# A change to a kernel

A Trainium2 kernel in raw Bass. Each change is traced through the code before it is run; then its result is given, and at the end why.

## The inputs

From the reference program:

~~~python
D_MODEL = 1024
BATCH = 1
SEQ = 512
DEPTH = 1
DEC_BATCH = 8
DEC_SEQ = 1
PAST_LEN = 4096
PAGE_SIZE = 128
D_CONV = D_MODEL
CONV_K = 31
GLA_HEADS = 4
GLA_DK = D_MODEL // 2
GLA_DV = D_MODEL
GLA_HK = GLA_DK // GLA_HEADS
GLA_HV = GLA_DV // GLA_HEADS
GLA_RANK = 16
GLA_TAU = 16.0
GLA_CHUNK = 64
D_FF = ((8 * D_MODEL // 3 + 255) // 256) * 256
N_ADA = 9
EPS = 1e-6
IN_SPLITS = (D_CONV, D_CONV, GLA_DK, GLA_DK, GLA_DV, GLA_DV, GLA_RANK, D_MODEL, D_MODEL)
N_IN = sum(IN_SPLITS)
kernel_name = 'hybrid_conformer_gla_decoder_step'
_drawn_inputs = setup_inputs
def setup_inputs(seed: int = 0) -> dict:
    key = jax.random.key(seed)
    ks = jax.random.split(key, 40)
    def nrm(k, shape, scale):
        return jax.random.normal(k, shape, dtype=jnp.float32) * scale
    def gain(k, shape):
        return 1.0 + nrm(k, shape, 0.02)
    L = DEPTH
    return {
        'x_prompt': nrm(ks[0], (BATCH, SEQ, D_MODEL), 1.0),
        'x_sample': nrm(ks[1], (DEC_BATCH, DEC_SEQ, D_MODEL), 1.0),
        'c_prompt': nrm(ks[2], (BATCH, D_MODEL), 1.0),
        'c_sample': nrm(ks[3], (DEC_BATCH, D_MODEL), 1.0),
        'state_conv': nrm(ks[4], (L, DEC_BATCH, CONV_K - 1, D_CONV), 0.5),
        'state_gla': nrm(ks[5], (L, DEC_BATCH, GLA_HEADS, GLA_HK, GLA_HV), 0.5),
        'w_ada': nrm(ks[6], (L, D_MODEL, N_ADA * D_MODEL), 0.5 * D_MODEL ** -0.5),
        'b_ada': nrm(ks[7], (L, N_ADA * D_MODEL), 0.01),
        'norm_ffn1': gain(ks[8], (L, D_MODEL)),
        'ffn1_gate': nrm(ks[9], (L, D_MODEL, D_FF), D_MODEL ** -0.5),
        'ffn1_up': nrm(ks[10], (L, D_MODEL, D_FF), D_MODEL ** -0.5),
        'ffn1_down': nrm(ks[11], (L, D_FF, D_MODEL), D_FF ** -0.5),
        'norm_mix': gain(ks[12], (L, D_MODEL)),
        'w_in': nrm(ks[13], (L, D_MODEL, N_IN), D_MODEL ** -0.5),
        'conv_w': nrm(ks[14], (L, CONV_K, D_CONV), CONV_K ** -0.5),
        'conv_b': nrm(ks[15], (L, D_CONV), 0.02),
        'conv_ln_g': gain(ks[16], (L, D_CONV)),
        'conv_ln_b': nrm(ks[17], (L, D_CONV), 0.02),
        'w_conv_out': nrm(ks[18], (L, D_CONV, D_MODEL), D_CONV ** -0.5),
        'w_alpha': nrm(ks[19], (L, GLA_RANK, GLA_DK), GLA_RANK ** -0.5),
        'b_alpha': nrm(ks[20], (L, GLA_DK), 0.1),
        'gla_norm': gain(ks[21], (L, GLA_DV)),
        'w_gla_out': nrm(ks[22], (L, GLA_DV, D_MODEL), GLA_DV ** -0.5),
        'w_out': nrm(ks[23], (L, D_MODEL, D_MODEL), D_MODEL ** -0.5),
        'norm_ffn2': gain(ks[24], (L, D_MODEL)),
        'ffn2_gate': nrm(ks[25], (L, D_MODEL, D_FF), D_MODEL ** -0.5),
        'ffn2_up': nrm(ks[26], (L, D_MODEL, D_FF), D_MODEL ** -0.5),
        'ffn2_down': nrm(ks[27], (L, D_FF, D_MODEL), D_FF ** -0.5),
        'norm_final': gain(ks[28], (D_MODEL,)),
        'w_ada_final': nrm(ks[29], (D_MODEL, 2 * D_MODEL), 0.5 * D_MODEL ** -0.5),
        'b_ada_final': nrm(ks[30], (2 * D_MODEL,), 0.01),
    }
def setup_inputs(seed=0):
    import zlib
    import numpy as np
    out = dict(_drawn_inputs(seed))
    spreads = {}
    factors = {'norm_ffn1': 8.0,
     'conv_b': 8.0,
     'conv_ln_g': 64.0,
     'conv_ln_b': 64.0,
     'gla_norm': 64.0,
     'norm_ffn2': 22.698,
     'norm_final': 7.582,
     'b_ada_final': 4.214}
    for name, (base, spread) in spreads.items():
        noise = np.random.default_rng([zlib.crc32(name.encode()), seed]).standard_normal(out[name].shape)
        drawn = base * np.exp(spread * noise) if base else spread * noise
        out[name] = __import__('jax').numpy.asarray(drawn.astype(out[name].dtype))
    for name, factor in factors.items():
        out[name] = (out[name] * factor).astype(out[name].dtype)
    return out
~~~

## The kernel

This version passes the check below. Parts that the changes do not touch are left out, as marked.

~~~python
from contextlib import ExitStack
import numpy as np
import concourse.bass as bass
from concourse import mybir
F32 = mybir.dt.float32
F32R = mybir.dt.float32r
BF16 = mybir.dt.bfloat16
U16 = mybir.dt.uint16
ALU = mybir.AluOpType
ACT = mybir.ActivationFunctionType
AX_X = mybir.AxisListType.X
P = 128
D = 1024
KT = D // P
NP = 512
NS = 8
N = NP + NS
HALF = N // 2
# ... lines 19 to 27 left out
EPS = 1e-6
# ... lines 29 to 32 left out
VECS = ["norm_ffn1", "norm_mix", "norm_ffn2", "norm_final", "conv_b", "conv_ln_g", "conv_ln_b",
        "gla_norm", "b_alpha"]
VROW = {name: 8 * j for j, name in enumerate(VECS)}
NVEC = 8 * 8 + 4
# ... lines 37 to 42 stand in the diff
NADA = 88
(SH1, SC1, GT1, SH2, SC2, GT2, SH3, SC3, GT3, SHF, SCF) = range(11)
class Lin:
    def __init__(self, base, per=0, i=None):
        self.base, self.per, self.i = base, per, i
    def __add__(self, k):
        return Lin(self.base + k, self.per, self.i)
    def half(self):
        return Lin(self.base // 2, self.per // 2, self.i)
    def value(self, mul=1, add=0):
        v = self.base * mul + add
        return v if self.i is None else self.i * (self.per * mul) + v
class Chain:
# ... lines 56 to 66 left out
    def wait(self, back=0):
        self.eng.wait_ge(self.sem, self.n.value(add=-back))
    def link(self, ins):
        self.mark(ins)
        self.wait()
# ... lines 72 to 77 left out
ADA_SLABS = NADA // 2
# ... lines 79 to 89 left out
def decoder_step(nc, a, o):
    at, UNITS = plan()
    A = {k: v for k, v in a.items()}
    with ExitStack() as ctx:
# ... lines 94 to 140 left out
        xtok, convs, vtok, ytok, o_lo = overlay(
            ("xtok", [P, 4, D], F32), ("convs", [P, 2 * D + KT * NS * TAPS], F32),
            ("vtok", [P, NC, D], F32), ("ytok", [P, 4, D], F32), ("o_lo", [P, KT, N], F32R))
        rows, wa1, o_hi, u = overlay(("rows", [P, 2 * D + 4 * P], F32), ("wa1", [P, 2, KT, 256], F32R),
# ... lines 145 to 150 left out
        sg = sb("sg", [P, 4, N])
        mod = sb("mod", [P, NADA, 10])
        vt = sb("vt", [P, NVEC + NADA])
# ... lines 154 to 156 left out
        ones = sb("ones", [P, P])
# ... lines 158 to 166 left out
        vs, km = x_rows[:, 0:D], x_rows[:, D:2 * D].rearrange("p (b n) -> p b n", b=NS)
        x_rows_d = nc.dram_tensor("x_rows_d", [NS, 4 * N], F32, kind="Internal").ap()
        ysrow = d[0:NS, 0:2, :].rearrange("p a n -> p (a n)")[:, 0:D]
# ... lines 170 to 183 left out
        pu = [ctx.enter_context(nc.psum_tensor(f"pu{p}", [P, 2, 512], F32)) for p in range(2)]
        pg = ctx.enter_context(nc.psum_tensor("pg", [P, 4, 512], F32))
# ... lines 186 to 200 left out
        s_sq, s_sqf, s_ss = sem("square_ready"), sem("square_added"), sem("sums_in_psum")
        s_root, s_rstd, s_xn = sem("root_ready"), sem("rstd_ready"), sem("x_times_rstd")
# ... lines 203 to 239 left out
        def halves(v):
            return v.rearrange("p (e n) -> p e n", e=2)
        @block.sync
        def _(sp):
# ... lines 244 to 246 left out
            def load(n, slot, src, k=KT):
                if n.i is not None or n.base >= 4:
                    sp.wait_ge(s_lo, n.value(add=-2))
                    sp.sem_inc(s_free, 1)
                sp.dma_start(raw[:, slot, 0:k, :], src).then_inc(s_raw[slot], 16)
# ... lines 252 to 288 left out
        def _(pool):
            def ada_load(m, w, c):
                if m.i is not None or m.base >= ADA0:
                    pool.wait_ge(s_wal, m.value(add=-1))
                    pool.sem_inc(s_afree, 1)
# ... lines 294 to 299 left out
            nc.gpsimd.memset(ones[:], 1.0).then_inc(s_const, 1)
# ... lines 301 to 309 left out
            nc.gpsimd.memset(eps[:], EPS).then_inc(s_const, 1)
# ... lines 311 to 342 left out
            for g in range(2):
                pool.dma_start(convs[0:120, g * D:(g + 1) * D], rows_st[g]).then_inc(s_ld["st"], 16)
# ... lines 345 to 352 left out
            pool.dma_start(o["conv_p"][0, 0], flat(sg[:])[0:TAPS - 1, 0:D]).then_inc(s_cst, 16)
            pool.dma_start(o["conv_s"][0, :, TAPS - 2, :], flat(sg[:])[TAPS - 1:TAPS - 1 + NS, 0:D]
# ... lines 355 to 378 left out
        def _(pe):
            mm = nc.tensor.matmul
            def weights_and_psum(n, p):
                pe.wait_ge(s_lo, n.value(add=1))
                if n.i is not None or n.base >= 2:
                    pe.wait_ge(s_evac[p], n.half().value())
            def unit(n, p, hi, lo, k_tiles=KT, ready=None, done=1):
                weights_and_psum(n, p)
                for k in range(k_tiles):
                    if ready is not None:
# ... lines 389 to 393 left out
                    for j, (w, m) in enumerate(((w_hi, hi), (w_hi, lo), (w_lo, hi))):
                        for e in range(2):
                            last = mm(pu[p][:, e, 0:HALF], w[p][:, k, :], m[:, k, e * HALF:(e + 1) * HALF],
                                      start=(k == 0 and j == 0), stop=(k == k_tiles - 1 and j == 2))
                last.then_inc(s_done, done)
            def unit_pair(n, hi, lo, s, v):
                for p in range(2):
                    weights_and_psum(n + p, p)
                for k in range(KT):
                    pe.wait_ge(s, v + k + 1)
                    for p in range(2):
                        for j, (w, m) in enumerate(((w_hi, hi), (w_hi, lo), (w_lo, hi))):
                            for e in range(2):
                                last = mm(pu[p][:, e, 0:HALF], w[p][:, k, :], m[:, k, e * HALF:(e + 1) * HALF],
# ... lines 408 to 410 left out
            def ada(m):
                slot = m.base % 2
                if m.i is not None or m.base >= 2:
                    pe.wait_ge(s_ar, m.value(add=-1))
                pe.wait_ge(s_wal, m.value(1, 1))
                for k in range(KT):
                    for j in range(2):
                        last = mm(pg[0:20, 2 + slot, 0:256], c_hl[:, k, :], wa[slot][:, j, k, :],
                                  start=(k == 0 and j == 0), stop=(k == KT - 1 and j == 1))
                last.then_inc(s_ad, 1)
            def ada_transpose(m):
                slot = m.base % 2
                if m.i is not None or m.base >= 2:
                    pe.wait_ge(s_mod, m.value(add=-1))
                pe.wait_ge(s_ar, m.value(1, 1))
                for e in range(2):
# ... lines 427 to 440 stand in the diff
                last = nc.tensor.transpose(pg[:, 0, 10 * t:10 * t + 9], crow[:, t * P:(t + 1) * P], ident[0:9, 0:9])
            last.then_inc(s_tp, 1)
# ... lines 443 to 445 left out
            nc.tensor.transpose(pg[:, 1, 0:NVEC], vrow, ident[0:NVEC, 0:NVEC])
            nc.tensor.transpose(pg[:, 1, NVEC:NVEC + NADA], brow, ident[0:NADA, 0:NADA])
# ... lines 448 to 475 left out
            pe.wait_ge(s_rstd, 1)
# ... lines 477 to 484 left out
            def ffn(which):
# ... lines 486 to 488 left out
                for g in range(3):
                    n0 = at[f"up{which}_{g}"]
                    for i, k in bodies(pe, GROUPS[g] // 2, g == 0):
                        if g == 0 and i is None:
                            unit_pair(Lin(n0), h_hi, h_lo, s_h, (which - 1) * 3 * KT)
                        for c in range(4):
                            if g or i is not None or c >= 2:
# ... lines 496 to 506 left out
            def state_transposes(t0):
                pe.wait_ge(s_ld["st"], 32)
                pe.wait_ge(s_rstd, 2)
# ... lines 510 to 513 left out
            def transpose_state(t):
                for g in range(2):
                    last = nc.tensor.transpose(pg[:, t % 4, g * 120:(g + 1) * 120],
                                               convs[0:120, g * D + t * P:g * D + (t + 1) * P], ident[0:120, 0:120])
                last.then_inc(s_cvt, 1)
            for i, k in bodies(pe, 4, 1):
                if i is None:
                    unit_pair(Lin(at["conv"]), h_hi, h_lo, s_h, KT)
                for c in range(4):
                    if i is not None or c >= 2:
                        unit(Lin(at["conv"] + 4 * k + c, 4, i), c % 2, h_hi, h_lo)
                    if i is None and c >= 2:
# ... lines 526 to 536 left out
            def logits(h):
# ... lines 538 to 544 left out
                for e in range(2):
                    last = mm(pg[:, b + e, 0:HALF], walpha[:, h * DK:(h + 1) * DK],
                              alr[:, e * HALF:(e + 1) * HALF], start=True, stop=True)
                last.then_inc(s_lg, 1)
            for i, k in bodies(pe, 2, 1):
                for c in range(4):
                    unit(Lin(at["qk"] + 4 * k + c, 4, i), c % 2, h_hi, h_lo)
                    if i is None and c == 0:
                        u_tails()
                    if i is None and c in (1, 2):
# ... lines 555 to 557 left out
            def v_transposes(i, k, e):
                for p in range(2):
                    pe.wait_ge(s_evac[p], Lin(at["v"] + 4 * k + 2 * e, 4, i).half().value(add=1))
                if i is not None or e:
                    pe.wait_ge(s_v, Lin(2 * k + e, 2, i).value())
                for t in range(2):
                    for c in range(NC):
                        q = c * DV + t * P
                        nc.tensor.transpose(pg[:, q // 512, q % 512:q % 512 + P],
                                            sg[:, 2 * e + t, c * CH:(c + 1) * CH], ident[:])
# ... lines 568 to 588 left out
            def chunk_states(h):
                pe.wait_ge(s_kr, h.value(2, 2))
                pe.wait_ge(s_gk, h.value(1, 1))
                for c in range(NC):
                    last = mm(pg[:, 2 + c // 2, (c % 2) * DV:(c % 2 + 1) * DV], KTK[:, c, :], VH[:, c, :],
# ... lines 594 to 601 left out
            def sample_outer(h, r):
                for b in range(4):
                    last = mm(pg[:, 2 + b // 2, (b % 2) * DV:(b % 2 + 1) * DV], km[:, 4 * r + b, :],
                              vs[:, bass.ds(h.value(DV), DV)], start=True, stop=True)
                last.then_inc(s_ko, 1)
            def sample_o(h):
                pe.wait_ge(s_sn, h.value(8, 8))
                q = tile(qk, h.value(2))
                for t in range(2):
                    for b in range(NS):
                        last = mm(pg[:, 2, t * NS + b:t * NS + b + 1], ST[:, b, t * P:(t + 1) * P],
                                  q[:, NP + b:NP + b + 1], start=True, stop=True)
                last.then_inc(s_o, 1)
            def prompt_o(h):
                pe.wait_ge(s_gp, h.value(8, 8))
                pe.wait_ge(s_oe, h.value(2, 1))
                for t in range(2):
                    for c in range(NC):
                        cs, ts = slice(c * CH, (c + 1) * CH), slice(t * P, (t + 1) * P)
                        last = mm(pg[:, 2 + t, cs], VH[:, c, ts], SC[:, cs], start=True, stop=(c == 0))
                        if c:
                            last = mm(pg[:, 2 + t, cs], SB[:, c - 1, ts], QS[:, cs], start=False, stop=True)
# ... lines 624 to 652 left out
            sums(sg[:, 2, :]).then_inc(s_ss, 1)
            norm_sums(2)
            def o_sums(h):
                pe.wait_ge(s_osq, h + 1)
                pe.wait_ge(s_rstd, 3)
                if h >= 2:
                    pe.wait_ge(s_or, h - 1)
                for e in range(2):
                    for t in range(2):
                        last = mm(pg[:, 2 * (h % 2) + e, 0:HALF], ones[:],
                                  work_t[:, 2 * h + t, e * HALF:(e + 1) * HALF], start=(t == 0), stop=(t == 1))
                last.then_inc(s_os, 1)
            for i, k in bodies(pe, 2, 1):
                for c in range(4):
                    if i is None and c in (0, 2):
# ... lines 668 to 691 left out
        def _(act):
            af = nc.scalar.activation
            chain = Chain(act, s_ac)
# ... lines 695 to 702 left out
            def ada_split(m):
                if m.i is not None or m.base >= 2:
                    act.wait_ge(s_ad, m.value(add=-1))
                src, s_loaded, v = ada_slot(m)
                act.wait_ge(s_loaded, v)
                nc.scalar.copy(wa[m.base % 2][:, 0], src).then_inc(s_wah, 1)
            def ada_rows(m):
                slot = m.base % 2
                if m.i is not None or m.base >= 2:
# ... lines 712 to 714 left out
            def psum(p):
                return pu[p][:, :, 0:HALF]
            def square(q, t, src, s=None, v=0):
                if t.i is not None or t.base >= 2:
                    act.wait_ge(s_sqf, t.value(add=KT * q - 1))
# ... lines 720 to 729 stand in the diff
                    full = sg[:, t % 2, 0:NP]
                    af(full, full, ACT.Identity, bias=mod[:, 8 * sh + t, 0:1], scale=mod[:, 8 * sc + t, 0:1]
                       ).then_inc(s_hf, 1)
# ... lines 733 to 740 left out
            for name in VECS:
                v = A[name] if name == "norm_final" else A[name][0]
                r = v.shape[0] // P
                act.dma_start(vrow[VROW[name]:VROW[name] + r, :], v.rearrange("(r n) -> r n", n=P)
# ... lines 745 to 751 left out
            act.wait_ge(s_td, 1)
            act.wait_ge(s_tp, 1)
            af(c_f[:, :, 0:9], pg[:, 0, 0:80].rearrange("p (t n) -> p t n", n=10)[:, :, 0:9], ACT.Silu
# ... lines 755 to 760 stand in the diff
            act.wait_ge(s_tp, 2 + KT)
            act.wait_ge(s_te, 1 + KT)
            act.wait_ge(s_td, 1 + KT)
            ada_split(Lin(1))
            ada_rows(Lin(0))
            ada_split(Lin(2))
            for t in range(KT):
# ... lines 768 to 774 stand in the diff
                    ada_split(Lin(m + 2))
                if m >= ADA0 - 2:
                    split_hi(Lin(m - (ADA0 - 2)), m % 2, 0)
# ... lines 778 to 780 left out
            def ffn(which):
# ... lines 782 to 786 left out
                for g in range(3):
                    n0 = at[f"up{which}_{g}"]
                    a0 = (which - 1) * (FF // P) + sum(GROUPS[:g])
                    for i, k0 in bodies(act, GROUPS[g] // 2, n0 == 0):
                        for c in range(4):
# ... lines 792 to 794 left out
                            if c < 2:
                                act.wait_ge(s_a, hidden(HIDDEN0))
                                af(halves(sg[:, c, :]), psum(c), ACT.Silu).then_inc(s_evac[c], 1)
                            else:
                                act.wait_ge(s_evac[c % 2], n.half().value(1, 1))
                                nc.scalar.copy(tile(f_hi, Lin(2 * k0 + c - 2, 2, i).value()), sg[:, c - 2, :]
                                               ).then_inc(s_ahi, 1)
# ... lines 802 to 807 stand in the diff
                            square((1, 4)[which - 1], Lin(c), x, s_x, (2, 6)[which - 1] * KT)
                    else:
                        with act.Fori(0, 2) as i:
                            for c in range(4):
# ... lines 812 to 818 stand in the diff
                    n = Lin(n0 + c, per, i)
                    step(n)
                    if c < 2:
                        if i is not None:
                            act.wait_ge(s_evac[c], n.half().value())
                        af(halves(sg[:, c, :]), psum(c), ACT.Sigmoid).then_inc(s_evac[c], 1)
                    elif i is None:
# ... lines 826 to 835 left out
            for e in (1, 0):
                nc.scalar.copy(alr[:, e * HALF:(e + 1) * HALF], pu[0][0:RANK, e, 0:HALF]).then_inc(s_evac[e], 2)
            for c in range(2):
                act.wait_ge(s_raw[1], Lin(n).half().half().value(16, 16))
                act.sem_inc(s_hi, 1)
# ... lines 841 to 843 left out
            def z_out(h):
                act.wait_ge(s_lg, h + 1)
                b = 2 * (h % 2)
                af(halves(lb[:, h, :]), pg[:, b:b + 2, 0:HALF], ACT.Identity,
                   bias=vt[:, VROW["b_alpha"] + h:VROW["b_alpha"] + h + 1]).then_inc(s_z, 1)
            def log1p(heads):
                for h in heads:
                    act.wait_ge(s_az, h + 1)
                    w = sg[:, 2 + h % 2, :]
                    chain.mark(af(w, w, ACT.Exp, scale=-1.0))
                chain.wait()
                for h in heads:
                    w = sg[:, 2 + h % 2, :]
                    af(w, w, ACT.Ln, bias=ones[:, 0:1]).then_inc(s_l, 1)
            for i, k in bodies(act, 2, 1):
                for c in range(4):
                    step(Lin(at["qk"] + 4 * k + c, 4, i))
                    af(halves(tile(qk, Lin(2 * c + k, 1, i).value())), psum(c % 2), ACT.Copy,
                       scale=DK ** -0.5 if i is None else 1.0).then_inc(s_evac[c % 2], 1)
                    if i is None:
                        if c == 0:
                            act.wait_ge(s_ct, 1)
                            nc.scalar.copy(flat(sg[:])[0:38, 0:D].rearrange("p (e n) -> p e n", e=2), pg[0:38, 0:2, :]
# ... lines 867 to 876 left out
            with act.Fori(0, 2) as i:
                for c in range(4):
                    step(Lin(at["v"] + c, 4, i))
                    nc.scalar.copy(halves(sg[:, c, :]), psum(c % 2)).then_inc(s_evac[c % 2], 1)
# ... lines 881 to 887 left out
            def gate(i, c):
# ... lines 889 to 893 left out
                t = af(halves(sg[:, j, :]), psum(p), ACT.Tanh, scale=0.5)
                t.then_inc(s_gt if c < 4 else s_evac[p], 1)
                act.wait_ge(s_evac[p], n.half().value(1, 1))
                act.dma_start(gates_d[c // 4][bass.ds(i * 4 + j, 1)].rearrange("o p n -> (o p) n"), sg[:, j, :]
                              ).then_inc(s_gsp[j], 16)
# ... lines 899 to 904 stand in the diff
                    for s in range(6):
                        gate(i, 6 * hh + s)
                        if s == 0:
# ... lines 908 to 928 left out
                                           ).then_inc(s_oe, 1)
                            act.wait_ge(s_o, h.value(2, 2))
                            nc.scalar.copy(dst[:, :, 0:NP], pg[:, 2:4, :]).then_inc(s_oe, 1)
# ... lines 932 to 948 stand in the diff
                    act.wait_ge(s_os, j + 1)
                    af(halves(lb[:, j, :]), pg[:, b:b + 2, 0:HALF], ACT.Ln, scale=1 / DV, bias=eps[:]).then_inc(s_ol, 1)
                act.wait_ge(s_ol, h + 2)
                af(lb[:, h:h + 2, :], lb[:, h:h + 2, :], ACT.Exp, scale=-0.5).then_inc(s_om, 1)
            o_roots(0)
            for i, k in bodies(act, 2, 1):
                if i is None:
# ... lines 956 to 958 left out
                for c in range(4):
                    t = Lin(4 * k + c, 4, i)
                    if i is not None:
# ... lines 962 to 966 left out
            with act.Fori(0, 2) as i:
                for c in range(4):
                    step(Lin(at["ygla"] + c, 4, i))
                    act.wait_ge(s_mf, i * 4 + (c + 1))
                    nc.scalar.copy(tile(h_hi, i * 4 + c), sg[:, c % 2, :]).then_inc(s_mh, 1)
            for i, k in bodies(act, 2, 1):
# ... lines 973 to 982 stand in the diff
                   scale=mod[:, 8 * SCF + t, 0:1]).then_inc(s_yn, 1)
            act.wait_ge(s_yt, 1)
            nc.scalar.copy(ysrow.rearrange("p (e n) -> p e n", e=2), pu[0][0:NS, :, :]).then_inc(s_yse, 1)
        @block.vector
        def _(dve):
            V = nc.vector
            chain = Chain(dve, s_dv)
# ... lines 990 to 1000 left out
            def psum(p):
                return pu[p][:, :, 0:HALF]
            def part(j):
                return mod[:, 8 * j:8 * j + 8, :]
            def vec(r):
                return vt[:, r:r + KT].unsqueeze(2).to_broadcast([P, KT, 10])
# ... lines 1007 to 1011 left out
            def ada_out(m):
                dve.wait_ge(s_at, m.value(1, 1))
                bias = vt[:, bass.ds(m.value(2, NVEC), 2)].unsqueeze(2).to_broadcast([P, 2, 10])
# ... lines 1015 to 1017 left out
            def scale_of(j, gain):
                dve.wait_ge(s_mod, 4 * j + 4)
                chain.link(V.scalar_tensor_tensor(part(j), part(j), 1.0, vec(VROW[gain]), ALU.add, ALU.mult))
            def gate_of(j):
                dve.wait_ge(s_mod, 4 * j + 4)
                chain.link(V.tensor_scalar(part(j), part(j), 0.5, None, ALU.mult))
            def add_square(q, t):
                dve.wait_ge(s_sq, t.value(add=KT * q + 1))
                if t.i is None and t.base == 0:
                    V.tensor_copy(sg[:, 2, :], sg[:, 0, :]).then_inc(s_sqf, 1)
# ... lines 1028 to 1033 stand in the diff
                chain.link(V.scalar_tensor_tensor(halves(w), ps, n * EPS, halves(w), ALU.add, ALU.mult))
                chain.link(V.tensor_scalar(w, w, -0.5 / n, 1.5, ALU.mult, ALU.add))
# ... lines 1036 to 1042 stand in the diff
                dve.wait_ge(s_rstd, j + 1)
                def samples():
                    rs = sg[:, 3, NP:N].unsqueeze(1).to_broadcast([P, KT, NS])
                    chain.link(V.tensor_tensor(hs[:], x[:, :, NP:N], rs, ALU.mult))
                    chain.link(V.tensor_tensor(hs[:], hs[:], part(sc)[:, :, 1:9], ALU.mult))
                    if final:
                        V.tensor_tensor(x[:, :, NP:N], hs[:], part(sh)[:, :, 1:9], ALU.add).then_inc(s_ys, 1)
                    else:
                        chain.link(V.tensor_tensor(hs[:], hs[:], part(sh)[:, :, 1:9], ALU.add))
                        chain.link(V.tensor_copy(h_hi[:, :, NP:N], hs[:]))
                        V.tensor_tensor(h_lo[:, :, NP:N], hs[:], h_hi[:, :, NP:N].bitcast(F32), ALU.subtract)
                def normed(t):
# ... lines 1055 to 1058 left out
                    V.tensor_tensor(sg[:, t % 2, 0:NP], x[:, t, 0:NP], sg[:, 3, 0:NP], ALU.mult).then_inc(s_xn, 1)
# ... lines 1060 to 1064 left out
                for t in range(KT):
# ... lines 1066 to 1071 left out
                    if not final:
                        dve.wait_ge(s_hh, KT * j + t + 1)
                        V.tensor_tensor(h_lo[:, t, 0:NP], sg[:, t % 2, 0:NP], h_hi[:, t, 0:NP].bitcast(F32),
                                        ALU.subtract).then_inc(s_h, 1)
            def residual(n, m, gt):
                p = n.base % 2
                g = lambda a, b: flat(mod[:, bass.ds(m + 8 * gt, 1), a:b])
                ps = pu[p]
                V.scalar_tensor_tensor(tile(x, m, 0, HALF), ps[:, 0, 0:HALF], g(0, 1), tile(x, m, 0, HALF),
                                       ALU.mult, ALU.add)
                V.scalar_tensor_tensor(tile(x, m, HALF, NP), ps[:, 1, 0:NP - HALF], g(0, 1), tile(x, m, HALF, NP),
                                       ALU.mult, ALU.add)
                V.tensor_tensor(t8[:, p, :], ps[:, 1, NP - HALF:HALF], g(1, 9), ALU.mult).then_inc(s_evac[p], 1)
                dve.wait_ge(s_evac[p], n.half().value(1, 1))
                V.tensor_tensor(tile(x, m, NP, N), tile(x, m, NP, N), t8[:, p, :], ALU.add).then_inc(s_x, 1)
            V.memset(c_f[:], 0.0).then_inc(s_cf, 1)
# ... lines 1088 to 1094 stand in the diff
            ada_split(Lin(0))
# ... lines 1096 to 1105 stand in the diff
                if 2 <= m < ADA0 - 2:
                    ada_split(Lin(m + 2))
                ada_out(Lin(m))
# ... lines 1109 to 1114 left out
            def ffn(which, gt):
# ... lines 1116 to 1121 left out
                for g in range(3):
                    n0 = at[f"up{which}_{g}"]
                    a1 = a0 + sum(GROUPS[:g])
                    for i, k0 in bodies(dve, GROUPS[g] // 2, n0 == 0):
                        for c in range(4):
                            n = Lin(n0 + 4 * k0 + c, 4, i)
                            step(n)
                            if c >= 2:
                                p = c % 2
                                s = sg[:, p, :]
                                dve.wait_ge(s_evac[p], (n + (-2)).half().value(1, 1))
                                V.tensor_tensor(halves(s), halves(s), psum(p), ALU.mult).then_inc(s_evac[p], 1)
# ... lines 1134 to 1141 left out
                    if g == 2:
                        q = (1, 4)[which - 1]
                        for c in range(8):
                            step(Lin(n0 + c), n0 + c + 2 < UNITS)
                            residual(Lin(n0 + c), c, gt)
# ... lines 1147 to 1153 stand in the diff
                                n = Lin(n0 + c, 4, i)
                                step(n)
                                residual(n, i * 4 + c, gt)
# ... lines 1157 to 1161 left out
            chain.link(V.memset(u[:, :, 0:TAPS - 1], 0.0))
            V.memset(SC, 0.0)
            def conv_first(pair):
                for t in (2 * pair, 2 * pair + 1):
                    conv.mark(V.tensor_scalar(d[:, t, 0:NP], u[:, t, 0:NP], cw[:, t:t + 1],
                                              vt[:, VROW["conv_b"] + t:VROW["conv_b"] + t + 1], ALU.mult, ALU.add))
            def conv_taps(pair, tap, count):
                for s in range(count):
                    for t in (2 * pair, 2 * pair + 1):
                        conv.wait(back=1)
                        conv.mark(V.scalar_tensor_tensor(
                            d[:, t, 0:NP], flat(u[:, t:t + 1, bass.ds(tap + s, NP)]),
                            cw[:, bass.ds((tap + s) * KT + t, 1)], d[:, t, 0:NP], ALU.mult, ALU.add))
            def conv_units(i, n0, per, t0, taps=False):
                for c in range(4):
                    n = Lin(n0 + c, per, i)
                    step(n)
                    if c >= 2:
                        p = c % 2
                        dve.wait_ge(s_evac[p], (n + (-2)).half().value(1, 1))
                        V.tensor_tensor(halves(tile(u, t0 + p, TAPS - 1, UP)), halves(sg[:, p, :]), psum(p),
                                        ALU.mult).then_inc(s_evac[p], 1)
# ... lines 1184 to 1194 left out
            for c in range(2):
                dve.wait_ge(s_raw[1], Lin(n).half().half().value(16, 16))
                dve.wait_ge(s_hi, n + 3 + c)
                dve.sem_inc(s_lo, 1)
            for c in range(2, 4):
                step(Lin(n + c))
            def sample_conv():
# ... lines 1202 to 1204 left out
                chain.link(V.tensor_copy(sT[:, :, :, TAPS - 1], u[:, :, UP - NS:UP]))
                taps = cw[:].rearrange("p (j t) -> p t j", t=KT)
                for t in range(KT):
                    chain.mark(V.tensor_tensor(sT[:, t], sT[:, t], taps[:, t:t + 1, :].to_broadcast([P, NS, TAPS]),
                                               ALU.mult))
                chain.wait()
                for t in range(KT):
                    chain.mark(V.tensor_reduce(d[:, t, NP:N], sT[:, t], AX_X, ALU.add))
                chain.wait()
                V.tensor_tensor(d[:, :, NP:N], d[:, :, NP:N],
                                vt[:, VROW["conv_b"]:VROW["conv_b"] + KT].unsqueeze(2).to_broadcast([P, KT, NS]),
                                ALU.add).then_inc(s_cvs, 1)
            def abs_z(h):
                dve.wait_ge(s_z, h + 1)
                z = lb[:, h, :]
                V.scalar_tensor_tensor(sg[:, 2 + h % 2, :], z, -1.0, z, ALU.mult, ALU.max).then_inc(s_az, 1)
            def decay(h):
                z = lb[:, h, :]
                dve.wait_ge(s_l, h + 1)
                chain.link(V.scalar_tensor_tensor(z, z, 0.0, sg[:, 2 + h % 2, :], ALU.min, ALU.subtract))
                for c in range(NC):
                    v = lb[:, h, c * CH:(c + 1) * CH]
                    last = V.tensor_tensor_scan(v, ones[:], v, 0.0, ALU.mult, ALU.add)
# ... lines 1228 to 1265 left out
            def mix(h, l):
# ... lines 1267 to 1273 left out
                V.tensor_tensor(m[:, :, 1, :], e[:, :, 1, :], q[:, :, 1, :], ALU.mult)
                V.tensor_tensor(m[:, :, 0, :], e[:, :, 0, :], k[:, :, 0, :], ALU.mult).then_inc(s_gm, 1)
            def merge(h, l):
                if l:
                    dve.wait_ge(s_gp, h.value(8, l))
                    dve.sem_inc(s_merge, 1)
# ... lines 1280 to 1282 left out
            def sample_states(h, r):
                dve.wait_ge(s_ko, h.value(2, r + 1))
                for b in range(4):
                    j = 4 * r + b
                    V.scalar_tensor_tensor(ST[:, j, :], ST[:, j, :], EB[:, NP + j:NP + j + 1],
                                           pg[:, 2 + b // 2, (b % 2) * DV:(b % 2 + 1) * DV],
                                           ALU.mult, ALU.add).then_inc(s_sn, 1)
            with dve.Fori(0, 2) as i:
                conv.loop(i, 46)
                chain.loop(i, 5)
                for hh in range(2):
                    h = Lin(hh, 2, i)
                    for s in range(6):
# ... lines 1296 to 1298 left out
                        if c < 4:
                            dve.wait_ge(s_gt, i * 4 + (c + 1))
                            V.scalar_tensor_tensor(halves(sg[:, c, :]), halves(sg[:, c, :]), 1.0, psum(c % 2),
                                                   ALU.add, ALU.mult).then_inc(s_evac[c % 2], 1)
                        if s == 0:
# ... lines 1304 to 1309 left out
                            V.tensor_tensor(M_[:, 0, 0:NP], E_[:, 0, :], tile(qk, h.value(2, 1), 0, NP),
                                            ALU.mult).then_inc(s_gm, 1)
                            diff(h, 0)
                            diff(h, 1)
                        if s == 1:
                            dve.wait_ge(s_kt, h.value(1, 1))
                            V.tensor_tensor(QS, EB[:, 0:NP], tile(qk, h.value(2), 0, NP), ALU.mult).then_inc(s_gm, 1)
# ... lines 1317 to 1321 left out
                            V.tensor_tensor(km, ks8[:].unsqueeze(1).to_broadcast([NS, NS, DK]),
                                            ident[0:NS, 0:NS].unsqueeze(2).to_broadcast([NS, NS, DK]),
                                            ALU.mult).then_inc(s_km, 1)
                        if s == 2:
# ... lines 1326 to 1328 left out
                            for k in range(1, NC):
                                dve.wait_ge(s_S, h.value(4, k))
                                V.scalar_tensor_tensor(SB[:, k, :], SB[:, k - 1, :], EB[:, k * CH + CH - 1:(k + 1) * CH],
                                                       pg[:, 2 + k // 2, (k % 2) * DV:(k % 2 + 1) * DV],
                                                       ALU.mult, ALU.add).then_inc(s_S, 1)
# ... lines 1334 to 1346 left out
                        if s == 4:
# ... lines 1348 to 1351 left out
                            V.tensor_scalar(M_[:, 1, 0:NP], tile(qk, h.value(2, 1), 0, NP), 1.0, None, ALU.mult
                                            ).then_inc(s_gm, 1)
                            merge(h, 5)
                        if s == 5:
                            dve.wait_ge(s_gg, h.value(8, 8))
                            dve.sem_inc(s_merge, 1)
# ... lines 1358 to 1362 left out
                        if c == 11:
                            for t in range(5):
                                chain.link(V.tensor_tensor(lb[:, 0, :], (d if t == 0 else lb)[:, 0, :],
                                                           d[:, t + 1, :], ALU.add))
            conv.end(2)
            chain.end(2)
# ... lines 1369 to 1371 left out
            V.tensor_tensor(sg[:, 2, :], lb[:, 0, :], d[:, 6, :], ALU.add).then_inc(s_ln, 1)
            dve.wait_ge(s_ln, 1)
            V.tensor_tensor(sg[:, 2, :], sg[:, 2, :], d[:, 7, :], ALU.add).then_inc(s_ln, 1)
            dve.wait_ge(s_ss, 3)
            chain.link(V.tensor_scalar(halves(sg[:, 3, :]), pg[:, 0:2, 0:HALF], 1 / D, None, ALU.mult))
            def centered(t):
                V.tensor_tensor(d[:, t, :], d[:, t, :], sg[:, 3, :], ALU.subtract).then_inc(s_cen, 1)
            def scaled(t):
                V.tensor_tensor(d[:, t, :], d[:, t, :], sg[:, 3, :], ALU.mult).then_inc(s_xn, 1)
            centered(0)
            centered(1)
# ... lines 1383 to 1389 stand in the diff
            scaled(1)
            for t in range(KT):
                if t + 2 < KT:
# ... lines 1393 to 1395 left out
            def o_rstd(h):
# ... lines 1397 to 1399 left out
                refine(lb[:, h, :], pg[:, 2 * (h % 2):2 * (h % 2) + 2, 0:HALF], DV).then_inc(s_or, 1)
            def yconv_unit(t):
                step(t + at["yconv"])
                m = halves(tile(work_t, t.value(add=KT)))
                V.scalar_tensor_tensor(m, m, 1.0, psum(t.base % 2), ALU.add, ALU.mult).then_inc(s_evac[t.base % 2], 1)
            o_rstd(0)
            o_rstd(1)
            gn = vt[:, VROW["gla_norm"]:VROW["gla_norm"] + KT]
            chain.link(V.tensor_scalar(gn, gn, 0.5, None, ALU.mult))
            dve.wait_ge(s_gr["gc"], 16)
            for i, k in bodies(dve, 2, 1):
                if i is None:
# ... lines 1412 to 1417 left out
                for c in range(4):
                    t = Lin(4 * k + c, 4, i)
                    if i is not None:
# ... lines 1421 to 1424 left out
                    V.tensor_tensor(ot, ot, tile(lb, Lin(2 * k + c // 2, 2, i).value()), ALU.mult).then_inc(s_ox, 1)
                    dve.wait_ge(s_ox, t.value(add=1))
                    V.scalar_tensor_tensor(ot, ot, vt[:, bass.ds(t.value(add=VROW["gla_norm"]), 1)],
                                           tile(d, t.value()), ALU.mult, ALU.mult).then_inc(s_of, 1)
# ... lines 1429 to 1432 left out
            with dve.Fori(0, 2) as i:
                for c in range(4):
# ... lines 1435 to 1437 left out
                    s = sg[:, c % 2, :]
                    V.scalar_tensor_tensor(halves(s), halves(tile(work_t, t)), 1.0, psum(c % 2),
                                           ALU.add, ALU.mult).then_inc(s_evac[c % 2], 1)
# ... lines 1441 to 1445 left out
            for i, k in bodies(dve, 2, 1):
                for c in range(4):
                    n = Lin(at["out"] + 4 * k + c, 4, i)
                    step(n)
# ... lines 1450 to 1456 stand in the diff
            scale_of(SCF, "norm_final")
            modulate(4, SCF, SHF, final=True)
_INS = ["x_prompt", "x_sample", "c_prompt", "c_sample", "state_conv", "state_gla", "w_ada", "b_ada", "norm_ffn1",
        "ffn1_gate", "ffn1_up", "ffn1_down", "norm_mix", "w_in", "conv_w", "conv_b", "conv_ln_g", "conv_ln_b",
        "w_conv_out", "w_alpha", "b_alpha", "gla_norm", "w_gla_out", "w_out", "norm_ffn2", "ffn2_gate", "ffn2_up",
        "ffn2_down", "norm_final", "w_ada_final", "b_ada_final"]
_OUTS = {"y_prompt": (1, NP, D), "y_sample": (NS, 1, D), "conv_p": (1, 1, TAPS - 1, D),
         "gla_p": (1, 1, HEADS, DK, DV), "conv_s": (1, NS, TAPS - 1, D), "gla_s": (1, NS, HEADS, DK, DV)}
# ... lines 1465 to 1474 left out
~~~

## The check

Each version is built for the chip and then run in the instruction-level simulator with its race detector on. The run must end, and the outputs must be finite and agree with the reference within bounds. A version can fail by a data race, a semaphore race, a deadlock, NaN or inf, wrong values, a read of memory that it has not written, or a refusal by the build. The simulator fills memory that was never written with NaN and refuses most reads of bytes that still belong to an earlier tile.

## Change 1, to the kernel above

~~~diff
--- before.py
+++ after.py
@@ -37,6 +37,7 @@
 TAPS_AT = [1, 2, 1, 1, 2, 0, 1, 2, 1, 2, 2, 0]
 TAPS2_AT = [0, 0, 1, 1, 1, 2, 0, 0, 1, 1, 1, 0]
 HIDDEN0 = 2
+LN_EXP, SILU, SIGMOID, EXP_TANH = "natural_log_exp_and_others", "silu_and_others", "sigmoid_and_others", "exp_and_others"
 CONSTS = 30
 CONSTS_START = 3
 CONSTS_SMALL = 7
@@ -427,14 +428,16 @@
                     last = mm(pg[:, slot, 10 * e:10 * e + 10], rows_a[:, slot, e * P:(e + 1) * P], sel[:],
                               start=True, stop=True)
                 last.then_inc(s_at, 1)
-            def sums(src, b=0):
+            def sums(src, start=True, stop=True):
                 for e in range(2):
-                    last = mm(pg[:, b + e, 0:HALF], ones[:], src[:, e * HALF:(e + 1) * HALF],
-                              start=True, stop=True)
+                    last = mm(pg[:, e, 0:HALF], ones[:], src[:, e * HALF:(e + 1) * HALF],
+                              start=start, stop=stop)
                 return last
             def norm_sums(q):
-                pe.wait_ge(s_sqf, KT * (q + 1))
-                sums(sg[:, 2, :]).then_inc(s_ss, 1)
+                pe.wait_ge(s_sqf, KT * (q + 1) - 1)
+                sums(sg[:, 2, :], stop=False)
+                pe.wait_ge(s_sq, KT * (q + 1))
+                sums(sg[:, 1, :], start=False).then_inc(s_ss, 1)
             pe.wait_ge(s_const, CONSTS_START)
             pe.wait_ge(s_ld["c"], 32)
             for t in range(KT):
@@ -720,10 +723,12 @@
                 if s is not None:
                     act.wait_ge(s, t.value(add=v + 1))
                 af(sg[:, t.base % 2, :], tile(src, t.value()), ACT.Square).then_inc(s_sq, 1)
-            def rstd(ss):
+            def rstd(ss, then):
                 act.wait_ge(s_ss, ss)
                 chain.link(af(halves(sg[:, 3, :]), pg[:, 0:2, 0:HALF], ACT.Ln, scale=1 / D, bias=eps[:]))
                 af(sg[:, 3, :], sg[:, 3, :], ACT.Exp, scale=-0.5).then_inc(s_root, 1)
+                if then is not None:
+                    act.preload_act_table_set(then)
             def modulate(j, sc, sh):
                 for t in range(KT):
                     act.wait_ge(s_xn, KT * j + t + 1)
@@ -755,6 +760,7 @@
                ).then_inc(s_te, 1)
             act.wait_ge(s_te, 1)
             nc.scalar.copy(c_hl[:, :, 0:10], c_f[:]).then_inc(s_c, 1)
+            act.preload_act_table_set(LN_EXP)
             for t in range(KT):
                 act.wait_ge(s_tp, 3 + t)
                 nc.scalar.copy(x[:, t, 0:NP], pg[:, 2 + t % 2, :]).then_inc(s_te, 1)
@@ -768,7 +774,7 @@
                 square(0, Lin(t), x)
             ada_rows(Lin(1))
             ada_split(Lin(3))
-            rstd(1)
+            rstd(1, SILU)
             for m in range(2, ADA0):
                 ada_rows(Lin(m))
                 if m + 2 < ADA0:
@@ -802,6 +808,7 @@
                             ada_part(c, ADA_UP[g] + 2 * k0, i)
                     n0 = at[f"down{which}_{g}"]
                     if g == 2:
+                        act.preload_act_table_set(LN_EXP)
                         for c in range(8):
                             step(Lin(n0 + c), n0 + c + 2 < UNITS)
                             ada_part(c, ADA_DOWN[g], None, last=c // 4 == 1)
@@ -812,7 +819,7 @@
                                 step(Lin(n0 + c, 4, i))
                                 ada_part(c, ADA_DOWN[g], i)
             ffn(1)
-            rstd(2)
+            rstd(2, SIGMOID)
             modulate(1, SC2, SH2)
             def conv_units(i, n0, per):
                 for c in range(4):
@@ -899,6 +906,7 @@
             def exp(h, l):
                 act.wait_ge(s_gd, h.value(8, l + 2))
                 af(E_[:, l % 2, :], E_[:, l % 2, :], ACT.Exp, scale=1 / 16).then_inc(s_ge, 1)
+            act.preload_act_table_set(EXP_TANH)
             with act.Fori(0, 2) as i:
                 for hh in range(2):
                     h = Lin(hh, 2, i)
@@ -932,17 +940,19 @@
                 for j in range(4):
                     act.wait_ge(s_gsp[j], i * 48 + 48)
             act.wait_ge(s_oe, 2 * HEADS)
+            act.preload_act_table_set(LN_EXP)
             for h in range(HEADS):
                 af(work_t[:, 2 * h:2 * h + 2, :], qk[:, 2 * h:2 * h + 2, :], ACT.Square).then_inc(s_osq, 1)
             for t in range(KT):
                 square(2, Lin(t), d, s_cen)
-            rstd(4)
+            rstd(4, SILU)
             for t in range(KT):
                 act.wait_ge(s_xn, 2 * KT + t + 1)
                 af(d[:, t, :], d[:, t, :], ACT.Silu, scale=vt[:, VROW["conv_ln_g"] + t:VROW["conv_ln_g"] + t + 1],
                    bias=vt[:, VROW["conv_ln_b"] + t:VROW["conv_ln_b"] + t + 1]).then_inc(s_hf, 1)
                 act.wait_ge(s_hf, 2 * KT + t + 1)
                 nc.scalar.copy(h_hi[:, t, :], d[:, t, :]).then_inc(s_hh, 1)
+            act.preload_act_table_set(LN_EXP)
             def o_roots(h):
                 for j in (h, h + 1):
                     b = 2 * (j % 2)
@@ -973,10 +983,10 @@
                 for c in range(4):
                     step(Lin(at["out"] + 4 * k + c, 4, i))
                     square(3, Lin(4 * k + c, 4, i), x, s_x, 3 * KT)
-            rstd(5)
+            rstd(5, SILU)
             modulate(3, SC3, SH3)
             ffn(2)
-            rstd(6)
+            rstd(6, None)
             for t in range(KT):
                 act.wait_ge(s_xn, 4 * KT + t + 1)
                 af(x[:, t, 0:NP], sg[:, t % 2, 0:NP], ACT.Identity, bias=mod[:, 8 * SHF + t, 0:1],
@@ -1028,6 +1038,14 @@
                 else:
                     dve.wait_ge(s_sqf, t.value(add=KT * q))
                     V.tensor_tensor(sg[:, 2, :], sg[:, 2, :], sg[:, t.base % 2, :], ALU.add).then_inc(s_sqf, 1)
+            def last_square(q):
+                dve.wait_ge(s_sqf, KT * (q + 1) - 1)
+                dve.sem_inc(s_sqf, 1)
+            def refine_d(r, ps):
+                w = sg[:, 2, :]
+                chain.link(V.scalar_tensor_tensor(halves(w), ps, D * EPS, halves(r), ALU.add, ALU.mult))
+                chain.link(V.tensor_tensor(w, w, r, ALU.mult))
+                return V.scalar_tensor_tensor(r, w, -3.0 * D, r, ALU.add, ALU.mult)
             def refine(r, ps, n):
                 w = sg[:, 2, :]
                 chain.link(V.tensor_tensor(w, r, r, ALU.mult))
@@ -1036,7 +1054,7 @@
                 return V.tensor_tensor(r, r, w, ALU.mult)
             def rstd(j):
                 dve.wait_ge(s_root, j)
-                refine(sg[:, 3, :], pg[:, 0:2, 0:HALF], D).then_inc(s_rstd, 1)
+                refine_d(sg[:, 3, :], pg[:, 0:2, 0:HALF]).then_inc(s_rstd, 1)
             def modulate(j, sc, sh, final=False):
                 if j:
                     rstd(j + 1)
@@ -1088,7 +1106,7 @@
             V.memset(t8[:], 0.0).then_inc(s_a, HIDDEN0)
             dve.wait_ge(s_cf, 1)
             dve.wait_ge(s_tp, 2)
-            V.tensor_copy(vt[:], pg[:, 1, 0:NVEC + NADA])
+            chain.link(V.tensor_copy(vt[:], pg[:, 1, 0:NVEC + NADA]))
             V.tensor_copy(cw[:], pg[:, 1, 160:160 + TAPS * KT]).then_inc(s_td, 1)
             dve.wait_ge(s_c, 1)
             V.tensor_tensor(c_hl[:, :, 10:20], c_f[:], c_hl[:, :, 0:10].bitcast(F32), ALU.subtract).then_inc(s_c, 1)
@@ -1096,10 +1114,15 @@
             for t in range(KT):
                 dve.wait_ge(s_tp, 3 + t)
                 V.tensor_copy(x[:, t, NP:N], pg[:, t % 2, 0:NS]).then_inc(s_td, 1)
+            gains = vt[:, 0:VROW["norm_final"] + KT]
+            chain.link(V.tensor_scalar(gains, gains, -0.5 / D, None, ALU.mult))
+            gains = vt[:, VROW["conv_ln_g"]:VROW["conv_ln_g"] + KT]
+            chain.link(V.tensor_scalar(gains, gains, -0.5 / D, None, ALU.mult))
             ada_split(Lin(1))
             ada_split(Lin(2))
-            for t in range(KT):
+            for t in range(KT - 1):
                 add_square(0, Lin(t))
+            last_square(0)
             ada_split(Lin(3))
             rstd(1)
             for m in range(ADA0):
@@ -1147,7 +1170,7 @@
                             if c:
                                 add_square(q, Lin(c - 1))
                             ada_part(c, ADA_DOWN[g], None, last=c // 4 == 1)
-                        add_square(q, Lin(KT - 1))
+                        last_square(q)
                     else:
                         with dve.Fori(0, 2) as i:
                             for c in range(4):
@@ -1383,7 +1406,9 @@
             for t in range(KT):
                 if t + 2 < KT:
                     centered(t + 2)
-                add_square(2, Lin(t))
+                if t + 1 < KT:
+                    add_square(2, Lin(t))
+            last_square(2)
             rstd(3)
             dve.wait_ge(s_rstd, 3)
             scaled(0)
@@ -1450,7 +1475,7 @@
                     residual(n, Lin(4 * k + c, 4, i).value(), GT2)
                     if i is not None or c:
                         add_square(3, Lin(4 * k + c - 1, 4, i))
-            add_square(3, Lin(KT - 1))
+            last_square(3)
             scale_of(SC3, "norm_ffn2")
             modulate(3, SC3, SH3)
             ffn(2, GT3)
~~~

### Trace

1. The hunks, in the diff's order:
- Four table-set names are added.
- `sums` loses `b` and gains `start`/`stop`. `norm_sums(q)` now accumulates `sg[:,2]` after `s_sqf >= 8(q+1)-1`, then `sg[:,1]` after `s_sq >= 8(q+1)`, into `pg` banks 0 and 1.
- ACT `rstd` takes `then`. `preload_act_table_set` calls are added at phase edges.
- DVE gains `last_square` (wait on `s_sqf`, then `sem_inc`) and `refine_d` (scratch `sg[:,2]`, result `sg[:,3]`).
- The `vt` copy becomes a `chain.link`. Vectors `vt[:,0:32]` and `vt[:,40:48]` are scaled by -0.5/D.
- The last `add_square` of groups 0 to 4 becomes `last_square`.

2. Arithmetic of `refine_d`. Old: r(1.5 - (ps+D·EPS)r²/(2D)). New: w = (ps+D·EPS)·r, then w·r, then (w-3D)·r. With w near D this is about -2D·r, exactly -2D times the old result. Every user must carry -1/(2D) = -0.5/D.

3. Which users compensate? `VROW` gives norm_ffn1 0, norm_mix 8, norm_ffn2 16, norm_final 24, conv_b 32, conv_ln_g 40, conv_ln_b 48, gla_norm 56, b_alpha 64.
- `vt[:,0:VROW["norm_final"]+KT]` is 0:32, the four modulate gains.
- `scale_of` forms (part+1)·gain, so ACT's `scale=mod[...]` and the samples' `part(sc)` both carry the factor. Shifts are added afterwards.
- Conv LN: `scaled` multiplies by `sg[:,3]`, and Silu then takes `scale=vt[conv_ln_g]`, rows 40:48. The bias, rows 48:56, is unscaled, which is right.
- `o_rstd` still calls `refine(..., DV)`, and gla_norm is not scaled by D.
- Magnitudes are about 2048 times larger, harmless in fp32. The values close.

4. Is `vt` written before the gain scaling reads it? The Trainium skill's VectorE page says that DRAIN does not make a same-engine read-after-write safe. The copy is now `chain.link(V.tensor_copy(vt[:], ...))`, which marks and waits, and both scalings are linked too. The first `scale_of` follows. ACT reads conv_ln_g only after `s_xn` of group 2, posted later by DVE. Dropping one chained op from the refinement changes no absolute number, since `Chain` counts for itself. `chain.loop(i, 5)` covers a loop with no rstd in it. Closed.

5. Operands of `refine_d`. `halves(w)`, `ps` and `halves(r)` are [P,2,260], with one PSUM input and one SBUF input. The rest are SBUF fp32. Each intermediate link waits. The last op overwrites `r` at the same elements that it reads. `sg[:,2]` as scratch: PE finished reading it before `s_ss`, ACT waited for `s_ss` before `s_root`, and DVE waited for `s_root`. Closed.

6. `s_sqf`, group 0. `add_square(0..6)` raises it to 7; `last_square` waits for 7 and increments to 8. Group 1: `add_square(0)` gives 9, and `square` t=2 waits for 8·1+2-1 = 9. Its t=7 waits for 8+7-1 = 14, which is `add_square(5)`. PE waits for 15, which is `add_square(6)`, then `s_sq` 16. In group 4 the last add gives 39 and PE waits for 39 and 40. The increment cannot outrun the engine, because `dve.wait_ge(s_sqf, KT*(q+1)-1)` stands before it. One engine does all increments, so there is no semaphore race or deadlock.

7. Is the last square in `sg[:,1]`? t=7 has base 7; in group 3 the loop form has base 7 too. Both are odd, giving slot 1. Its previous reader was `add_square(5)`, covered by the wait for 14. The next writers are `normed(1)` after `s_rstd`, or a later group's work. PE's read completes before `s_ss`, which precedes `s_root` and `s_rstd`. Closed.

8. The accumulation. Order: bank 0 start, bank 1 start, bank 0 stop, bank 1 stop, with no PE instruction between them except a wait. By the Trainium skill's PSUM page `first_mm` clears one bank, so bank 1's start leaves bank 0's bits alone, and the second pair adds. The other printed caller, `sums(sg[:, 2, :])`, uses the defaults.

9. Are banks 0 and 1 free one add earlier?
- Group 0: the x-tail copies out of banks 0/1 post `s_td`, and ACT waits for `s_td >= 1+KT` before squaring. DVE's `ada_out(0)` follows `rstd(1)`.
- Group 2: the mean's read is `chain.link`ed before `centered`. `o_sums` waits for `s_rstd` 3.
- Group 3: `residual` reads only `pu`.
- Group 1 is the delicate one. `ada_transpose` writes `pg[:, slot]`, which is bank 0 or 1, and `ada_out` reads it. On DVE c=7 runs residual(7), `add_square(q, 6)`, then `ada_part(7)`. The old `add_square(7)` stood after `ada_part(7)` and ordered its reads before the sums. Now PE needs only 15 from a point before `ada_part(7)`, and `s_sq` 16, which follows `s_x` of residual(7).

10. Does `ada_part(7)` read bank 0/1? Its body, DVE lines 1116 to 1121, is left out, and so is PE's surrounding code with any `s_mod` wait. If an `ada_out` sits at an odd c with no PE wait, bank 1 would be overwritten while unread. If it sits at c=6 or PE waits for `s_mod`, the order holds. The printed lines do not decide it. The danger stays open.

11. Table preloads. Each sits outside a Fori: before the mixer loop, before group 2's down loop, and after each `rstd`. LN_EXP holds both Ln and Exp. The Trainium skill says that relu, copy, identity and the like are in every set. A wrong preload would cost time, since the build places a load before an activation that needs one. The distinct names number four, under the limit of eight. They touch no semaphore and no data buffer.

12. Ranking. The only unclosed suspicion is a bank 0/1 race between the group 1 sums and a late `ada_out`, which rests on omitted lines. The riskiest printed access is PE's read of `sg[:,1]`, closed by `pe.wait_ge(s_sq, KT * (q + 1))`. Algebra, counts and operands all close, so a pass is forecast, with a data race as the main alternative.

Verdict before the run: it passes the check (chance of passing: 62 in 100).

### Result

The version passed the check. It also gave the right result on a Trainium2 chip.

## Why change 1 passed

A near version failed with a semaphore race:

~~~text
SemaphoreRace: PE (I-915) waits for semaphore $136 square_added >= 7, which can be met by DVE (I-9842) (incremented it to 1), DVE (I-9845) (incremented it to 2), DVE (I-9848) (incremented it to 3), DVE (I-9851) (incremented it to 4), DVE (I-9854) (incremented it to 5), DVE (I-9857) (incremented it to 6), DVE (I-9860) (incremented it to 7) and also by DVE (I-9842) (incremented it to 1), DVE (I-9845) (incremented it to 2), DVE (I-9848) (incremented it to 3), DVE (I-9851) (incremented it to 4), DVE (I-9854) (incremented it to 5), DVE (I-9857) (incremented it to 6), DVE (I-9861) (incremented it to 8): on hardware the wait may pass after either.
~~~

From that version to this one:

~~~diff
--- before.py
+++ after.py
@@ -1039,5 +1039,6 @@
                     dve.wait_ge(s_sqf, t.value(add=KT * q))
                     V.tensor_tensor(sg[:, 2, :], sg[:, 2, :], sg[:, t.base % 2, :], ALU.add).then_inc(s_sqf, 1)
-            def last_square():
+            def last_square(q):
+                dve.wait_ge(s_sqf, KT * (q + 1) - 1)
                 dve.sem_inc(s_sqf, 1)
             def refine_d(r, ps):
@@ -1122,5 +1123,5 @@
             for t in range(KT - 1):
                 add_square(0, Lin(t))
-            last_square()
+            last_square(0)
             ada_split(Lin(3))
             rstd(1)
@@ -1170,5 +1171,5 @@
                                 add_square(q, Lin(c - 1))
                             ada_part(c, ADA_DOWN[g], None, last=c // 4 == 1)
-                        last_square()
+                        last_square(q)
                     else:
                         with dve.Fori(0, 2) as i:
@@ -1408,5 +1409,5 @@
                 if t + 1 < KT:
                     add_square(2, Lin(t))
-            last_square()
+            last_square(2)
             rstd(3)
             dve.wait_ge(s_rstd, 3)
@@ -1475,5 +1476,5 @@
                     if i is not None or c:
                         add_square(3, Lin(4 * k + c - 1, 4, i))
-            last_square()
+            last_square(3)
             scale_of(SC3, "norm_ffn2")
             modulate(3, SC3, SH3)
~~~

The easiest place to break was the filler increment. `norm_sums` now lets PE read `sg[:, 2, :]` after `s_sqf >= KT * (q + 1) - 1`, and the last square never passes through an add. So `last_square` must raise the count by one without standing in for an unfinished add.

`dve.sem_inc(s_sqf, 1)` is a sequencer instruction. The Trainium skill's PSUM page says the sequencer waits only for dispatch of earlier instructions, so such an increment is no completion signal.

The near version had no wait before it. Its message shows PE's wait for 7 met either by the seven increments ending in I-9860, or by the first six plus I-9861. The ids and counts make I-9860 the add of `add_square(0, Lin(6))` and I-9861 the bare increment. In the second case PE would sum `sg[:, 2, :]` without the seventh square.

Here `dve.wait_ge(s_sqf, KT * (q + 1) - 1)` holds the increment until 7 has been reached by adds alone. PE then takes the eighth square from `sg[:, 1, :]` after `pe.wait_ge(s_sq, KT * (q + 1))`. The factor -2D from `refine_d` is cancelled by the -0.5/D on `vt`.

The trace in hindsight. The forecast was right. Step 6 decided it, by quoting the wait in front of `sem_inc`. One sentence in it is false as a reason: "One engine does all increments, so there is no semaphore race". In the near version all the named increments are DVE's, and it raced; the wait alone protects. Step 11 is also inexact: it puts a preload after each `rstd`, but `rstd(6, None)` issues none, and its list leaves out the preloads after the `c_hl` copy, before the head squares and before `o_roots`. The verdict does not rest on it. The counts 7, 8, 9, 14, 15, 39 and 40 recount correctly, as does the factor -2D. Steps 9 and 10 left a bank 0/1 doubt over `ada_part` on left-out lines. The simulator pass shows no race there for this program, though not which line orders it; the chip run gave the right result but proves no order.

To carry over. When a bare `sem_inc` replaces an increment attached to an engine instruction, check that the same engine first has an explicit drain or a wait that shows its earlier instructions complete (for the count they post, or for something signalled only after that), or that the bare increment is ordered after every wait it could otherwise meet too early; one engine doing all increments is not enough.
